# A change to a kernel

A Trainium2 kernel in Tile. Each change is traced through the code before it is run; then its result is given, and at the end why.

## The inputs

From the reference program:

~~~python
D_MODEL = 1024
BATCH = 1
SEQ = 2048
DEPTH = 1
GRID_W = 64
CTX_LEN = 256
N_MIXERS = 3
EPS = 1e-6
D_FF = -(-8 * D_MODEL // (3 * 256)) * 256
D_RNN = (4 * D_MODEL // 3) // 256 * 256
LRU_BLOCK_W = 128
LRU_BLOCKS = D_RNN // LRU_BLOCK_W
LRU_C = 8.0
CONV_W = 4
CONV_LEFT = 2
NA_HEAD_DIM = 64
NA_HEADS = D_MODEL // NA_HEAD_DIM
WIN_ROWS = 8
WIN_COLS = 16
HG_DK = 128
HG_HEADS = D_MODEL // HG_DK
HG_DV = D_MODEL // HG_HEADS
HG_CHUNK = 64
kernel_name = 'hybrid_rglru_natten_hgrn2_prefix_trunk'
_drawn_inputs = setup_inputs
def setup_inputs(seed: int = 0) -> dict:
    key = jax.random.key(seed)
    ks = iter(jax.random.split(key, 32))
    def nrm(shape, scale):
        return scale * jax.random.normal(next(ks), shape, jnp.float32)
    n_a, n_b, n_c = [len(range(kind, DEPTH, N_MIXERS)) for kind in range(N_MIXERS)]
    u = jax.random.uniform(next(ks), (n_a, 2, D_RNN), jnp.float32, 0.9, 0.999)
    s = u ** (1.0 / LRU_C)
    inp = {}
    inp['x'] = nrm((BATCH, SEQ, D_MODEL), 1.0)
    inp['c'] = nrm((BATCH, D_MODEL), 1.0)
    inp['ctx'] = nrm((BATCH, CTX_LEN, D_MODEL), 1.0)
    inp['c_ctx'] = nrm((D_MODEL,), 1.0)
    inp['mod_w'] = nrm((DEPTH, D_MODEL, 6 * D_MODEL), D_MODEL ** -0.5)
    inp['mod_b'] = nrm((DEPTH, 6 * D_MODEL), 0.02)
    inp['norm_mix_g'] = 1.0 + nrm((DEPTH, D_MODEL), 0.02)
    inp['norm_ffn_g'] = 1.0 + nrm((DEPTH, D_MODEL), 0.02)
    inp['ffn_w_gu'] = nrm((DEPTH, D_MODEL, 2 * D_FF), D_MODEL ** -0.5)
    inp['ffn_w_down'] = nrm((DEPTH, D_FF, D_MODEL), D_FF ** -0.5)
    inp['lru_w_in'] = nrm((n_a, D_MODEL, 2 * D_RNN), D_MODEL ** -0.5)
    inp['lru_conv_w'] = nrm((n_a, CONV_W, D_RNN), CONV_W ** -0.5)
    inp['lru_conv_b'] = nrm((n_a, D_RNN), 0.02)
    inp['lru_gate_w'] = nrm((n_a, 2, 2, LRU_BLOCKS, LRU_BLOCK_W, LRU_BLOCK_W), LRU_BLOCK_W ** -0.5)
    inp['lru_gate_b'] = nrm((n_a, 2, 2, D_RNN), 0.02)
    inp['lru_lambda'] = jnp.log(s) - jnp.log1p(-s)
    inp['lru_w_out'] = nrm((n_a, D_RNN, D_MODEL), D_RNN ** -0.5)
    inp['na_w_qkv'] = nrm((n_b, D_MODEL, 3 * D_MODEL), D_MODEL ** -0.5)
    inp['na_q_norm_g'] = 1.0 + nrm((n_b, NA_HEAD_DIM), 0.02)
    inp['na_k_norm_g'] = 1.0 + nrm((n_b, NA_HEAD_DIM), 0.02)
    inp['na_rpb'] = nrm((n_b, NA_HEADS, 2 * WIN_ROWS - 1, 2 * WIN_COLS - 1), 0.05)
    inp['na_w_o'] = nrm((n_b, D_MODEL, D_MODEL), D_MODEL ** -0.5)
    inp['hg_w_in'] = nrm((n_c, D_MODEL, 5 * D_MODEL), D_MODEL ** -0.5)
    inp['hg_lb_logits'] = nrm((DEPTH, D_MODEL), 0.1)
    inp['hg_norm_g'] = 1.0 + nrm((n_c, HG_DV), 0.02)
    inp['hg_w_o'] = nrm((n_c, D_MODEL, D_MODEL), D_MODEL ** -0.5)
    return inp
def setup_inputs(seed=0):
    import zlib
    import numpy as np
    out = dict(_drawn_inputs(seed))
    spreads = {}
    factors = {'ctx': 3.35, 'norm_mix_g': 3.055, 'norm_ffn_g': 8.0, 'lru_gate_b': 8.0}
    for name, (base, spread) in spreads.items():
        noise = np.random.default_rng([zlib.crc32(name.encode()), seed]).standard_normal(out[name].shape)
        drawn = base * np.exp(spread * noise) if base else spread * noise
        out[name] = __import__('jax').numpy.asarray(drawn.astype(out[name].dtype))
    for name, factor in factors.items():
        out[name] = (out[name] * factor).astype(out[name].dtype)
    return out
~~~

## The kernel

This version passes the check below. Parts that the changes do not touch are left out, as marked.

~~~python
import concourse.bass as bass
import concourse.tile as tile
from concourse import mybir
from concourse.masks import make_identity
F32 = mybir.dt.float32
F32R = mybir.dt.float32r
I32 = mybir.dt.int32
AF = mybir.ActivationFunctionType
ALU = mybir.AluOpType
PSUM = bass.MemoryType.PSUM
P = 128
D = 1024
KD = D // P
R = 1280
NB = R // P
FF = 2816
NF = FF // P
T = 2048
C = 512
NC_ = T // C
S = 2 * C
TC = 256
TX = TC + 2
EPS = 1e-6
LRU_C = 8.0
LD = 10
EV = 6
OPS = 6
RAWS = 4
WS = 9
class ByTag:
    def __init__(self, pools, groups):
        self.pool = {t: p for p, g in zip(pools, groups) for t in g}
    def tile(self, shape, dtype, *, tag, **kw):
        return self.pool[tag].tile(shape, dtype, tag=tag, **kw)
class Trunk:
    def __init__(self, tc, io):
        self.tc, self.nc, self.io = tc, tc.nc, io
        self.last_table = self.after = None
        self.manual = False
    def table(self, ins):
        if self.last_table is not None and not self.manual:
            self.behind(ins, self.last_table)
        self.last_table = ins.ins.name
        return ins
    def behind(self, ins, name):
        self.tc.add_manual_dep(
            ins.ins, name, mybir.DependencyInfo(mybir.DependencyClass.NoSync, mybir.DependencyReason.DATA),
            reason="order within a queue")
    def act(self, out, in_, func, bias=0.0, scale=1.0):
        return self.table(self.nc.scalar.activation(out, in_, func, bias=bias, scale=scale))
    def parts(self, raw, name, n=2 * C):
        nc = self.nc
        t = self.wp.tile([P, 2, n], F32R, tag="op", name=f"op_{name}", bufs=OPS)
        nc.scalar.copy(t[:, 0, :], raw)
        nc.vector.tensor_tensor(out=t[:, 1, :], in0=raw, in1=t[:, 0, :].bitcast(F32), op=ALU.subtract)
        return t
    def raw(self, src, name):
        t = self.wp.tile([P, 2 * C], F32, tag="raw", name=f"raw_{name}", bufs=RAWS)[:, : src.shape[-1]]
        dma = self.nc.sync.dma_start(t, src)
        self.last_raw = dma.ins.name
        if self.after:
            self.behind(dma, self.after)
        return t
    def unit(self, src, name, whole=False):
        with self.tc.high_priority(offset=self.w_off):
            raw = self.raw(src, name)
            t = self.parts(raw, name, src.shape[-1])
        return t if whole else (t[:, 0, :], t[:, 1, :])
    def mm3(self, ps, w, x, first, last, shared=False):
        mm = self.nc.tensor.matmul
        ins = mm(ps, w[0], x[0], start=first, stop=False, skip_group_check=shared)
        mm(ps, w[0], x[1], start=False, stop=False, skip_group_check=shared)
        mm(ps, w[1], x[0], start=False, stop=last, skip_group_check=shared)
        return ins
    def bank(self, name, n=C):
        if self.first:
            return self.pair(name)[:, :n]
        return self.pp.tile([P, C], F32, tag="ps", name=name, bufs=8)[:, :n]
    def rstd_of(self, ss, name):
        nc = self.nc
        n = ss.shape[-1]
        sm = lambda s, dt=F32: self.sp.tile([P, n], dt, tag=f"rs_{s}{n}", name=f"{name}_{s}", bufs=2)
# ... lines 84 to 88 left out
        for _ in range(3):
# ... lines 90 to 94 left out
    def spread(self, y, name):
        nc = self.nc
        n = y.shape[-1]
        diag = self.sp.tile([P, n, P], F32, tag="diag", name=f"{name}_diag", bufs=1)
        nc.vector.tensor_tensor(
            out=diag, in0=self.ident.unsqueeze(1).broadcast_to((P, n, P)),
            in1=y.unsqueeze(2).broadcast_to((P, n, P)), op=ALU.mult)
        ps = self.bank(f"{name}_bc", n * P)
        nc.tensor.matmul(ps, self.ones, diag.rearrange("p n t -> p (n t)"), start=True, stop=True)
        return ps
    def bc_sbuf(self, ps, name):
        n = ps.shape[-1]
        bc = self.sp.tile([P, C], F32, tag="bc", name=f"bc{name}", bufs=2)[:, :n]
        self.nc.scalar.copy(bc, ps)
        return bc
    def load(self, key, shape):
        t = self.cp.tile(list(shape), F32, name=f"c_{key}")
        self.nc.sync.dma_start(t, self.io[key])
        return t
    def constants(self):
        nc, cp = self.nc, self.cp
        self.ident = cp.tile([P, P], F32, name="ident")
        make_identity(nc, self.ident)
        self.ones = cp.tile([P, P], F32, name="ones")
# ... lines 119 to 121 left out
        self.g_mix = self.load("g_mix", (P, KD))
        self.lam = self.load("lam", (P, 2 * NB))
        self.sc = cp.tile([P, KD, 2], F32, name="silu_c")
        self.act(self.sc, cc, AF.Silu)
        self.mb1 = cp.tile([P, 48], F32, name="mod_b1")
        nc.vector.tensor_scalar_add(self.mb1, self.mod_b, 1.0)
    def constants_rest(self):
        cp = self.cp
        self.g_ffn = self.load("g_ffn", (P, KD))
        self.conv_w = self.load("conv_w", (P, NB, 4))
        self.conv_b = self.load("conv_b", (P, NB))
        self.gate_b = self.load("gate_b", (P, 2, 2, NB))
        self.state = cp.tile([P, 2, NB], F32, name="state")
        self.halo = cp.tile([P, NB, 4], F32, name="halo")
    def decay(self):
        nc, cp, lam = self.nc, self.cp, self.lam
        v = nc.vector
        t = lambda s: cp.tile([P, 2 * NB], F32, name=f"sp_{s}")
# ... lines 140 to 154 left out
        self.c_a = cp.tile([P, 2, NB], F32, name="c_a")
        self.c_t = cp.tile([P, 2, NB], F32, name="c_t")
        v.tensor_scalar_mul(self.c_a.rearrange("p d n -> p (d n)"), p, -LRU_C)
        v.tensor_scalar_mul(self.c_t.rearrange("p d n -> p (d n)"), p, 0.5 * LRU_C)
    def silu_row(self):
        self.sc_row = self.te.tile([P, D], F32, tag="row", name="silu_row", bufs=1)
        for q in range(2):
            row = self.spread(self.sc[:, 4 * q : 4 * q + 4, 0], f"silu{q}")
            self.nc.vector.tensor_copy(self.sc_row[:, q * C : (q + 1) * C], row)
    def mod_operands(self):
        nc = self.nc
        z = self.cp.tile([P, KD, 4], F32, name="mod_z")
        nc.vector.memset(z, 0.0)
        nc.vector.tensor_copy(z[:, :, 0:2], self.sc)
        st = self.cp.tile([P, KD, 4], F32R, name="mod_st")
        nc.vector.tensor_copy(st, z)
        nc.vector.tensor_tensor(out=st[:, :, 2:4], in0=self.sc, in1=st[:, :, 0:2].bitcast(F32), op=ALU.subtract)
        sel = self.cp.tile([P, 2], F32, name="sel")
        nc.vector.tensor_tensor(out=sel, in0=self.ident[:, 0:2], in1=self.ident[:, 2:4], op=ALU.add)
        self.mod_z, self.mod_st, self.sel = z, st, sel
    def mod_load(self, q):
        ts = []
        for half in range(2):
            t = self.hp.tile([P, KD // 2, C], F32, tag="hx", name=f"modf{q}_{half}", bufs=KD)
            self.nc.sync.dma_start(t, self.io["mod_f"][q, half])
            ts.append(t)
        return ts
    def mod_split(self, ts, q):
        return [self.parts(ts[1][:, 2 * j : 2 * j + 2, :].rearrange("p a c -> p (a c)"), f"modf{q}_{j}")
                for j in range(2)]
    def mod_quarter(self, q, ts, hl):
# ... lines 186 to 189 left out
        for k in range(4, KD):
            for w in range(2):
                x = hl[(k - 4) // 2][:, w, (k % 2) * C : (k % 2 + 1) * C]
                nc.tensor.matmul(ps, self.mod_st[:, k, :], x, start=False, stop=(k == KD - 1 and w == 1))
        rows = self.wp.tile([P, S], F32, tag="raw", name=f"mod_rows{q}", bufs=RAWS)[:4, :C]
        nc.scalar.copy(rows, ps)
# ... lines 196 to 200 left out
    def mod_apply(self, q, pc):
        v = self.nc.vector
        kb, part = (q // 2) * 4, q % 2
        ks = slice(kb, kb + 4)
        wide = lambda t: t.unsqueeze(2).broadcast_to((P, 4, 2))
        if part == 0:
            v.tensor_tensor(out=self.B[:, ks, :], in0=pc, in1=wide(self.mod_b[:, ks]), op=ALU.add)
        else:
            v.tensor_tensor(out=self.A[:, ks, :], in0=pc, in1=wide(self.mb1[:, KD + kb : KD + kb + 4]), op=ALU.add)
            v.tensor_tensor(out=self.A[:, ks, :], in0=self.A[:, ks, :], in1=wide(self.g_mix[:, ks]), op=ALU.mult)
    def mod_rest(self, m):
        nc = self.nc
        if m == 2 * KD:
            self.modv = self.cp.tile([P, 32], F32, name="modv")
        raw = self.wp.tile([P, D], F32, tag="raw", name=f"raw_mod{m}", bufs=RAWS)
        nc.sync.dma_start(raw, self.io["mod_t"][m])
        j = m - 2 * KD
        nc.vector.scalar_tensor_tensor(out=raw, in0=raw, scalar=1.0, in1=self.sc_row, op0=ALU.mult, op1=ALU.mult,
                                       accum_out=self.modv[:, j : j + 1])
        if m % KD == KD - 1:
            part = self.modv[:, j - KD + 1 : j + 1]
            nc.vector.tensor_tensor(out=part, in0=part, in1=self.mod_b[:, m - KD + 1 : m + 1], op=ALU.add)
        if m == 5 * KD - 1:
            self.A2 = self.cp.tile([P, KD], F32, name="A_ffn")
            nc.vector.scalar_tensor_tensor(out=self.A2, in0=self.modv[:, 16:24], scalar=1.0,
                                           in1=self.g_ffn, op0=ALU.add, op1=ALU.mult)
    def token_stats(self, t0, j, n, name):
        nc = self.nc
        xt = self.wp.tile([P, D], F32, tag="raw", name=f"xtok{name}{j}", bufs=RAWS)
        nc.sync.dma_start(xt, self.io["x"][t0 + j * P : t0 + (j + 1) * P])
        if j == 0:
            self.ss = self.cp.tile([P, n], F32, name=f"ss_{name}")
        nc.scalar.activation(xt, xt, AF.Square, accum_out=self.ss[:, j : j + 1])
        return self.rstd_of(self.ss, f"rstd_{name}") if j == n - 1 else None
    def column_stats(self, xs, n, name):
        nc = self.nc
        acc = self.wp.tile([P, S], F32, tag="raw", name=f"acc_{name}", bufs=RAWS)[:, :n]
        for k, x in enumerate(xs):
            if k == 0:
                nc.scalar.activation(acc, x, AF.Square)
            else:
                sq = self.wp.tile([P, S], F32, tag="raw", name=f"sq_{name}{k}", bufs=RAWS)[:, :n]
                nc.scalar.activation(sq, x, AF.Square)
                nc.vector.tensor_tensor(out=acc, in0=acc, in1=sq, op=ALU.add)
        return acc
    def context_extra(self, xc, bc):
        v = self.nc.vector
        for h, t in enumerate(xc):
            x = t[:, :, TC:]
            ks = slice(4 * h, 4 * h + 4)
            wide = lambda c: c[:, ks, 0:1].broadcast_to((P, 4, 2))
            v.tensor_tensor(out=x, in0=x, in1=bc.unsqueeze(1).broadcast_to((P, 4, 2)), op=ALU.mult)
            v.tensor_tensor(out=x, in0=x, in1=wide(self.A), op=ALU.mult)
            v.tensor_tensor(out=x, in0=x, in1=wide(self.B), op=ALU.add)
    def apply(self, items):
        v = self.nc.vector
        def scale(x, bc, a, b, h, l):
            v.scalar_tensor_tensor(out=x, in0=x, scalar=a, in1=bc, op0=ALU.mult, op1=ALU.mult)
        scale(*items[0])
        for i, (x, bc, a, b, h, l) in enumerate(items):
            self.nc.scalar.activation(h, x, AF.Identity, bias=b, scale=1.0)
            if i + 1 < len(items):
                scale(*items[i + 1])
            v.scalar_tensor_tensor(out=l, in0=x, scalar=b, in1=h.bitcast(F32), op0=ALU.add, op1=ALU.subtract)
    def apply_context(self, xc, bc):
        nc = self.nc
        ts = [self.hp.tile([P, 2, 2, TX], F32R, tag="hc", name=f"hc{j}", bufs=4) for j in range(KD // 2)]
        self.context_extra(xc, bc[:, 3 * P - 2 : 3 * P])
        for j, t in enumerate(ts):
            nc.scalar.copy(t[:, :, 0, TC:], xc[j // 2][:, 2 * j % 4 : 2 * j % 4 + 2, TC:])
        self.apply([(xc[k // 4][:, k % 4, :TC], bc[:, :TC], self.A[:, k, 1:2], self.B[:, k, 1:2],
                     ts[k // 2][:, k % 2, 0, :TC], ts[k // 2][:, k % 2, 1, :TC]) for k in range(KD)])
        for j, t in enumerate(ts):
            x = xc[j // 2][:, 2 * j % 4 : 2 * j % 4 + 2, TC:]
            nc.vector.tensor_tensor(out=t[:, :, 1, TC:], in0=x, in1=t[:, :, 0, TC:].bitcast(F32), op=ALU.subtract)
        self.hc = [(ts[k // 2][:, k % 2, 0, :], ts[k // 2][:, k % 2, 1, :]) for k in range(KD)]
    def hx_tiles(self, s):
        ts = [self.hp.tile([P, 2, S], F32R, tag="hx", name=f"hx{s}_{k}", bufs=KD) for k in range(KD)]
        return [(t[:, 0, :], t[:, 1, :]) for t in ts]
    def row_diag(self, y, name):
        n = y.shape[-1]
        t = self.wp.tile([P, S], F32, tag="raw", name=f"{name}_diag", bufs=RAWS)[:, : n * P]
        self.nc.vector.tensor_tensor(
            out=t.rearrange("p (n t) -> p n t", n=n), in0=self.ident.unsqueeze(1).broadcast_to((P, n, P)),
            in1=y.unsqueeze(2).broadcast_to((P, n, P)), op=ALU.mult)
        return t
    def row_bc(self, diag, name):
        n = diag.shape[-1]
        row = self.te.tile([P, S], F32, tag="bc1", name=f"bc{name}", bufs=1)[:, :n]
        ps = self.pair(f"{name}_bc")
        for a in range(0, n, C):
            self.nc.tensor.matmul(ps[:, a : a + C], self.ones, diag[:, a : a + C], start=True, stop=True)
        self.nc.scalar.copy(row, ps[:, :n])
        return row
    def pair(self, name):
        return self.pp.tile([P, S], F32, tag="p2", name=name, bufs=4)
    def project(self, s, ps, w, halves=(0, 1), ctx=None):
        for k in range(KD):
            ws = slice(k * P, (k + 1) * P)
            wk = (w[0][:, ws], w[1][:, ws])
            if ctx:
                mm = self.mm3(ps, wk, ctx[k], k == 0, k == KD - 1)
            for q in () if ctx else halves:
                qs = slice(q * C, (q + 1) * C)
                h, l = self.hx[s][k]
                mm = self.mm3(ps[:, qs], wk, (h[:, qs], l[:, qs]), k == 0, k == KD - 1)
        return mm
    def rec_unit(self, s, n, w):
        psc = None
        if s == 0:
            psc = self.pair(f"ps_recc_{n}")[:, :TX]
        ps = self.pair(f"ps_rec{s}_{n}")
        if s == 0:
            self.project(s, ps, w, (0,))
            self.project(s, psc, w, ctx=self.hc)
            self.project(s, ps, w, (1,))
        else:
            self.project(s, ps, w)
        return ps, psc
    def taps(self, u, ps, n, L, head):
        nc = self.nc
        cw, cb = self.conv_w[:, n], self.conv_b[:, n : n + 1]
        v = nc.vector
        if head is None:
            v.tensor_scalar(out=u[:, 0:4], in0=self.ones[:, 0:4], scalar1=cb, scalar2=None, op0=ALU.mult)
        else:
            v.tensor_copy(u[:, 0:4], head)
        nc.scalar.activation(u[:, 4 : 4 + L], ps, AF.Identity, bias=cb, scale=cw[:, 0:1])
        for i in range(1, 4):
            part = u[:, 4 - i : 4 - i + L]
            v.scalar_tensor_tensor(out=part, in0=ps, scalar=cw[:, i : i + 1], in1=part, op0=ALU.mult, op1=ALU.add)
    def u_parts(self, t, u):
        self.nc.scalar.copy(t[:, 0, :], u)
        self.nc.vector.tensor_tensor(out=t[:, 1, :], in0=u, in1=t[:, 0, :].bitcast(F32), op=ALU.subtract)
        return t
    def conv(self, s, n, ps, psc):
        v = self.nc.vector
        U = dict(s=s, n=n)
        if s == 0:
            uc = self.tp.tile([P, TC + 4], F32, tag="uc", name=f"uc_{n}", bufs=3)
            self.taps(uc, psc[:, :TC], n, TC, None)
            U["uc"] = uc[:, 2 : 2 + TC]
        u = self.te.tile([P, S + 4], F32, tag="u", name=f"u{s}_{n}", bufs=2)
        self.taps(u, ps, n, S, None if s == 0 else self.halo[:, n, :])
        if s == 0:
            last = u[:, S + 1 : S + 2]
            v.scalar_tensor_tensor(out=last, in0=psc[:, TC : TC + 1], scalar=self.conv_w[:, n, 3:4], in1=last,
                                   op0=ALU.mult, op1=ALU.add)
            v.tensor_copy(self.halo[:, n, :], u[:, S : S + 4])
        U["u"] = u[:, 2 : 2 + S]
        return U
    def conv_parts(self, U):
        s, n = U["s"], U["n"]
        if s == 0:
            cu = self.tp.tile([P, 2, TC], F32R, tag="cu", name=f"cu_{n}", bufs=2)
            U["cp"] = self.u_parts(cu, U["uc"])
        hl = self.wp.tile([P, 2, S], F32R, tag="op", name=f"uhl{s}_{n}", bufs=OPS)
        U["p"] = self.u_parts(hl, U["u"])
    def gate_unit(self, s, n, w):
        ps = self.pair(f"ps_gate{s}_{n}")
        self.project(s, ps, w)
        return ps
    def gate_out(self, s, n, ps):
        nc = self.nc
        if s == 1:
            g = self.hp.tile([P, S], F32, tag="hc", name=f"g{s}_{n}", bufs=4)
            self.act(g, ps, AF.Gelu_apprx_tanh)
            self.gel[n] = g
        else:
            g = self.wtile(f"g{s}_{n}")
            nc.scalar.copy(g, ps)
            nc.sync.dma_start(self.d_g[n], g)
    def wtile(self, name):
        return self.tp.tile([P, S], F32, tag="w", name=name, bufs=WS)
    def ctile(self, name):
        return self.tp.tile([P, 2, TC], F32, tag="cw", name=name, bufs=4)
    def z_unit(self, U, gw):
        nc = self.nc
        s, n = U["s"], U["n"]
        part = lambda t, a, b: (t[:, 0, a:b], t[:, 1, a:b])
        wg = lambda d, q: part(gw, (2 * d + q) * P, (2 * d + q + 1) * P)
        bias = lambda d, q: self.gate_b[:, d, q, n : n + 1]
        U["r"], U["i"] = [], []
        if s == 0:
            rc, ic = self.ctile(f"rc{n}"), self.ctile(f"ic{n}")
            psc = self.pair(f"ps_zc{n}").rearrange("p (d q t) -> p d q t", d=2, q=2)
            for d in range(2):
                for q in (1, 0):
                    self.mm3(psc[:, d, q, :], wg(d, q), part(U["cp"], 0, TC), q == 1, q == 0, shared=True)
            for d in range(2):
                for q, dst in ((1, ic), (0, rc)):
                    self.act(dst[:, d, :], psc[:, d, q, :], AF.Sigmoid, bias=bias(d, q))
            U["rc"], U["ic"] = rc, ic
        for d in range(2):
            r, i = self.wtile(f"r{s}_{n}_{d}"), self.wtile(f"i{s}_{n}_{d}")
            for q, dst in ((1, i), (0, r)):
                ps = self.pair(f"ps_z{s}_{n}_{d}{q}")
                for h in range(2):
                    self.mm3(ps[:, h * C : (h + 1) * C], wg(d, q), part(U["p"], h * C, (h + 1) * C), True, True)
                self.act(dst, ps, AF.Sigmoid, bias=bias(d, q))
            U["r"].append(r)
            U["i"].append(i)
    def z_inputs(self, U):
        nc = self.nc
        s, n = U["s"], U["n"]
        if s == 0:
            uc = U["uc"].unsqueeze(1).broadcast_to((P, 2, TC))
            nc.vector.tensor_tensor(out=U["ic"], in0=U["ic"], in1=uc, op=ALU.mult)
        for d in range(2):
            nc.vector.tensor_tensor(out=U["i"][d], in0=U["i"][d], in1=U["u"], op=ALU.mult)
        if s == 0:
            nc.sync.dma_start(self.d_ab[n][:, 0], U["r"][1])
            nc.sync.dma_start(self.d_ab[n][:, 1], U["i"][1])
    def scan_exp(self, U):
        s, n = U["s"], U["n"]
        ca, ct = (lambda d: self.c_a[:, d, n : n + 1]), (lambda d: self.c_t[:, d, n : n + 1])
        if s == 0:
            U["ac"] = self.ctile(f"ac{n}")
            for d in range(2):
                self.act(U["ac"][:, d, :], U["rc"][:, d, :], AF.Exp, scale=ca(d))
                self.act(U["rc"][:, d, :], U["rc"][:, d, :], AF.Tanh, scale=ct(d))
        U["a"] = [self.wtile(f"a{s}_{n}_{d}") for d in range(1 + s)]
        for d, a in enumerate(U["a"]):
            self.act(a, U["r"][d], AF.Exp, scale=ca(d))
            self.act(U["r"][d], U["r"][d], AF.Tanh, scale=ct(d))
    def scan_root(self, U):
        if U["s"] == 0:
            self.act(U["rc"], U["rc"], AF.Sqrt)
        for d in range(len(U["a"])):
            self.act(U["r"][d], U["r"][d], AF.Sqrt)
    def inflow(self, a, r, i):
        v = self.nc.vector
        v.scalar_tensor_tensor(out=r, in0=a, scalar=1.0, in1=r, op0=ALU.add, op1=ALU.mult)
        v.tensor_tensor(out=r, in0=r, in1=i, op=ALU.mult)
    def scan_context(self, U):
        v = self.nc.vector
        n, a, r, i = U["n"], U["ac"], U["rc"], U["ic"]
        self.inflow(a, r, i)
        for d in range(2):
            step = 1 - 2 * d
            v.tensor_tensor_scan(out=i[:, d, ::step], data0=a[:, d, ::step], data1=r[:, d, ::step], initial=0.0,
                                 op0=ALU.mult, op1=ALU.add)
            end = (TC - 1) * (1 - d)
            v.tensor_copy(self.state[:, d, n : n + 1], i[:, d, end : end + 1])
    def scan(self, U, d):
        nc = self.nc
        v = nc.vector
        s, n, a, r, i = U["s"], U["n"], U["a"][d], U["r"][d], U["i"][d]
        self.inflow(a, r, i)
        step, st = 1 - 2 * d, self.state[:, d, n : n + 1]
        v.tensor_tensor_scan(out=i[:, ::step], data0=a[:, ::step], data1=r[:, ::step], initial=st,
                             op0=ALU.mult, op1=ALU.add)
        if s == 0 or d == 1:
            end = (S - 1) * (1 - d)
            v.tensor_copy(st, i[:, end : end + 1])
        if s == 0:
            nc.sync.dma_start(self.d_hf[n], i)
    def rg_unit(self, n):
        nc = self.nc
        (f, b), g = self.rec.pop(n), self.gel.pop(n)
        nc.vector.tensor_tensor(out=f, in0=f, in1=b, op=ALU.add)
        nc.vector.tensor_tensor(out=f, in0=f, in1=g, op=ALU.mult)
        for q in range(2):
            nc.sync.dma_start(self.d_rg[2 + q][n // 2][:, n % 2, :], f[:, q * C : (q + 1) * C])
    def sweep1(self):
        nc, io = self.nc, self.io
        self.d_g = [self.dp.tile([P, S], F32, name=f"d_g{n}") for n in range(NB)]
        self.d_hf = [self.dp.tile([P, S], F32, name=f"d_hf{n}") for n in range(NB)]
        self.d_ab = [self.dp.tile([P, 2, S], F32, name=f"d_ab{n}") for n in range(NB)]
        self.d_rg = [[self.dp.tile([P, 2, C], F32, name=f"d_rg{c}_{n}") for n in range(NB // 2)] for c in range(NC_)]
        self.d_act = [[self.dp.tile([P, 2, C], F32, name=f"d_act{c}_{f}") for f in range(NF // 2)] for c in range(NC_)]
        self.d_x1 = [self.dp.tile([P, KD, C], F32, name=f"d_x1{c}") for c in range(NC_)]
        self.rec, self.gel, self.hx = {}, {}, {}
        blocks = [(s, n) for s in range(2) for n in range(NB)]
        order = {mybir.EngineType.PE, mybir.EngineType.Activation, mybir.EngineType.DVE}
        with self.tc.manual_schedule(engines=order):
            self.manual = True
            self.w_off = 0
            W, U0 = self.begin(blocks)
            self.w_off = 150
            self.blocks(blocks, W, U0)
            self.manual = False
    def fetch(self, W, kind, blocks, m):
        if m < len(blocks):
            src = self.io[dict(r="w_rec", g="w_gate", z="gate_w")[kind]][blocks[m][1]]
            W[kind, m] = self.unit(src, f"{kind}{m}", whole=kind == "z")
    def begin(self, blocks):
        nc, io = self.nc, self.io
        W = {}
        self.constants()
        mod = {0: self.mod_load(0)}
        xc = []
        for h in range(2):
            t = self.te.tile([P, 4, TX], F32, tag="u", name=f"xc{h}", bufs=2)
            nc.sync.dma_start(t, io["ctx_t"][:, 4 * h : 4 * h + 4, :])
            xc.append(t)
        mod[1] = self.mod_load(1)
        x0 = [self.wtile(f"x0_{k}") for k in range(KD)]
        for k in range(KD):
            nc.sync.dma_start(x0[k][:, :C], io["x_t"][0][:, k, :C])
        self.A = self.cp.tile([P, KD, 2], F32, name="A_mix")
        self.B = self.cp.tile([P, KD, 2], F32, name="B_mix")
        raw_r = self.raw(io["w_rec"][0], "r0")
        mod[2] = self.mod_load(2)
        mod[3] = self.mod_load(3)
        self.constants_rest()
        a, b = (lambda k: self.A[:, k, 0:1]), (lambda k: self.B[:, k, 0:1])
        first, second = slice(0, C), slice(C, S)
        self.mod_operands()
        self.silu_row()
        pm, hl = {}, {}
        hl[0] = self.mod_split(mod[0], 0)
        pm[0] = self.mod_quarter(0, mod[0], hl[0])
        acc = [self.column_stats([xc[k // 4][:, k % 4, :] for k in range(KD)], TX, "c")]
        hl[1] = self.mod_split(mod[1], 1)
        pm[1] = self.mod_quarter(1, mod[1], hl[1])
        self.decay()
        for q in range(2):
            self.mod_apply(q, pm[q])
        acc.append(self.column_stats([x0[k][:, :C] for k in range(KD)], C, "x"))
        ss = self.bank("ss_a")[:, :7]
        for i, (s, t0) in enumerate([(0, 0), (0, P), (0, TX - P)] + [(1, j * P) for j in range(4)]):
            nc.tensor.matmul(ss[:, i : i + 1], acc[s][:, t0 : t0 + P], self.ones[:, :1],
                             start=(i == 0), stop=(i == 6), skip_group_check=True)
        y = self.rstd_of(ss, "rstd_a")
        W["r", 0] = self.parts(raw_r, "r0")
        hl[2] = self.mod_split(mod[2], 2)
        diag = self.row_diag(y[:, 3:], "n1_0")
        pm[2] = self.mod_quarter(2, mod[2], hl[2])
        bc0 = self.row_bc(diag, "n1_0")
        bcc = self.bc_sbuf(self.spread(y[:, :3], "n1_c"), "n1_c")
        hx = self.hx[0] = self.hx_tiles(0)
        item = lambda k, cols, bc: (x0[k][:, cols], bc, a(k), b(k), hx[k][0][:, cols], hx[k][1][:, cols])
        self.apply([item(k, first, bc0) for k in range(4)])
        hl[3] = self.mod_split(mod[3], 3)
        pm[3] = self.mod_quarter(3, mod[3], hl[3])
        for q in (2, 3):
            self.mod_apply(q, pm[q])
        for k in range(4):
            y = self.token_stats(C, k, 4, "b")
        self.apply([item(k, first, bc0) for k in range(4, KD)])
        for k in range(KD):
            nc.sync.dma_start(x0[k][:, second], io["x_t"][0][:, k, second])
        self.fetch(W, "g", blocks, 0)
        t = W.pop(("r", 0))
        wr, wg = (t[:, 0, :], t[:, 1, :]), W.pop(("g", 0))
        pr, pg = self.pair("ps_rec0_0"), self.pair("ps_gate0_0")
        self.project(0, pr, wr, (0,))
        diag = self.row_diag(y, "n1_1")
        self.project(0, pg, wg, (0,))
        bc1 = self.row_bc(diag, "n1_1")
        self.apply_context(xc, bcc)
        psc = self.pair("ps_recc_0")[:, :TX]
        self.project(0, psc, wr, ctx=self.hc)
        self.apply([item(k, second, bc1) for k in range(KD)])
        self.project(0, pr, wr, (1,))
        self.project(0, pg, wg, (1,))
        self.fetch(W, "r", blocks, 1)
        U0 = self.conv(0, 0, pr, psc)
        self.conv_parts(U0)
        self.gate_out(0, 0, pg)
        return W, U0
    def blocks(self, blocks, W, U0):
        nc = self.nc
        M = len(blocks)
        rest = list(range(2 * KD, 6 * KD))
        U = {0: U0}
        turn = NB - 2
        def fetch(kind, m):
            self.fetch(W, kind, blocks, m)
        def modulation(n):
            for _ in range(n):
                if rest:
                    self.mod_rest(rest.pop(0))
        def rec(m):
            ps, psc = self.rec_unit(*blocks[m], W.pop(("r", m)))
            U[m] = self.conv(*blocks[m], ps, psc)
        def gate(m):
            return self.gate_unit(*blocks[m], W.pop(("g", m)))
        def z(m):
            self.z_unit(U[m], W.pop(("z", m)))
        for m in range(M + 1):
            p = m - 1 if m > 0 else None
            fetch("z", m)
            fetch("r", m + 2)
            if m == turn:
                diag = self.row_diag(y, "n1_2")
            else:
                modulation(2)
            if p is not None:
                self.scan_exp(U[p])
            if m + 1 < M and m + 1 != NB:
                rec(m + 1)
            if m == turn:
                row = self.row_bc(diag, "n1_2")
                xr = [self.hp.tile([P, S], F32, tag="hc", name=f"xr{k}", bufs=4) for k in range(4)]
                for k in range(4):
                    nc.sync.dma_start(xr[k], self.io["x_t"][1][:, k, :])
            if p is not None:
                self.scan_root(U[p])
                if U[p]["s"] == 0:
                    self.scan_context(U[p])
                self.scan(U[p], 0)
            if m != turn:
                modulation(2)
            if m + 1 < M and m + 1 != NB:
                self.conv_parts(U[m + 1])
            fetch("g", m + 1)
            if m < S // P:
                y = self.token_stats(S, m, S // P, "n")
            if p is not None and U[p]["s"] == 1:
                self.scan(U[p], 1)
                self.rec[U[p]["n"]] = U[p]["i"]
                self.rg_unit(U[p]["n"])
            if p is not None:
                del U[p]
            if m == turn:
                self.turn(gate, m, blocks, row, xr)
                z(m)
                self.z_inputs(U[m])
            elif m == turn + 1:
                z(m)
                self.z_inputs(U[m])
                rec(m + 1)
                self.conv_parts(U[m + 1])
            elif m < M:
                if m > 0:
                    self.gate_out(*blocks[m], gate(m))
                z(m)
                self.z_inputs(U[m])
    def turn(self, gate, m, blocks, row, xr):
        nc = self.nc
        v = nc.vector
        pg = gate(m)
        for k in range(4, KD):
            t = self.wtile(f"xr{k}")
            nc.sync.dma_start(t, self.io["x_t"][1][:, k, :])
            xr.append(t)
        scale = lambda k: v.scalar_tensor_tensor(
            out=xr[k], in0=xr[k], scalar=self.A[:, k, 0:1], in1=row, op0=ALU.mult, op1=ALU.mult)
        for k in range(4):
            scale(k)
        self.gate_out(*blocks[m], pg)
        pg = gate(m + 1)
        hx = self.hx[1] = self.hx_tiles(1)
        for k in range(KD):
            h, l = hx[k]
            b = self.B[:, k, 0:1]
            nc.scalar.activation(h, xr[k], AF.Identity, bias=b, scale=1.0)
            v.scalar_tensor_tensor(out=l, in0=xr[k], scalar=b, in1=h.bitcast(F32), op0=ALU.add, op1=ALU.subtract)
            if k + 4 < KD:
                scale(k + 4)
        self.gate_out(*blocks[m + 1], pg)
    def back_load(self, c, n):
        nc = self.nc
        cs = slice(c * C, (c + 1) * C)
        t = {k: self.tile2("ld", f"{k}{c}_{n}") for k in ("br", "bi", "bh", "bg", "ba")}
        srcs = (self.d_ab[n][:, 0], self.d_ab[n][:, 1], self.d_hf[n], self.d_g[n])
        for k, src in zip(("br", "bi", "bh", "bg"), srcs):
            self.behind(nc.sync.dma_start(t[k], src[:, cs]), self.last_raw)
        return t
    def back_units(self, c, ns):
        units = [(n, self.back_load(c, n)) for n in ns]
        for step in range(3):
            self.back_tables(units, step)
        self.back(c, units)
    def back_tables(self, units, step):
        act = self.act
        for n, t in units:
            if step == 0:
                act(t["bg"], t["bg"], AF.Gelu_apprx_tanh)
            elif step == 1:
                act(t["ba"], t["br"], AF.Exp, scale=self.c_a[:, 1, n : n + 1])
                act(t["br"], t["br"], AF.Tanh, scale=self.c_t[:, 1, n : n + 1])
            else:
                act(t["br"], t["br"], AF.Sqrt)
    def back(self, c, units):
        nc = self.nc
        for n, t in units:
            a, r, i, hf, g = (t[k] for k in ("ba", "br", "bi", "bh", "bg"))
            nc.vector.scalar_tensor_tensor(out=r, in0=a, scalar=1.0, in1=r, op0=ALU.add, op1=ALU.mult)
            nc.vector.tensor_tensor(out=r, in0=r, in1=i, op=ALU.mult)
            st = self.state[:, 1, n : n + 1]
            nc.vector.tensor_tensor_scan(out=i[:, ::-1], data0=a[:, ::-1], data1=r[:, ::-1],
                                         initial=st, op0=ALU.mult, op1=ALU.add)
            if c > 0:
                nc.vector.tensor_copy(st, i[:, 0:1])
            nc.vector.tensor_tensor(out=hf, in0=hf, in1=i, op=ALU.add)
            nc.vector.tensor_tensor(out=hf, in0=hf, in1=g, op=ALU.mult)
            nc.sync.dma_start(self.d_rg[c][n // 2][:, n % 2, :], hf)
    def rg_last(self, n, g):
        nc = self.nc
        t = self.rec.get(n)
        if t is None:
            t = self.te.tile([P, C], F32, tag="xr", name=f"rec_{n}", bufs=3)
            nc.sync.dma_start(t, self.d_rec[n])
        nc.vector.tensor_tensor(out=g, in0=t, in1=g, op=ALU.mult)
        nc.sync.dma_start(self.d_rg[NC_ - 1][n // 2][:, n % 2, :], g)
    def tile2(self, tag, name):
        return self.tp.tile([P, C], F32, tag=tag, name=name, bufs=dict(ld=LD, e=EV, acc=2)[tag])
    def rows(self, ps, w_src, x_srcs, name, after=None):
        m = len(w_src)
        for j in range(m):
            w = self.unit(w_src[j], f"w{name}_{j}")
            for q, x_src in enumerate(x_srcs):
                x = self.unit(x_src[j].rearrange("p a t -> p (a t)"), f"x{name}_{j}_{q}")
                for i in range(4):
                    for a in range(2):
                        ws, xs = slice(a * C + i * P, a * C + (i + 1) * P), slice(a * C, (a + 1) * C)
                        self.mm3(ps[q][i], (w[0][:, ws], w[1][:, ws]), (x[0][:, xs], x[1][:, xs]),
                                 j == a == 0, j == m - 1 and a == 1)
            if after:
                after(j)
    def w_out(self, s):
        nc = self.nc
        acc = [self.tile2("acc", f"acc{c}") for c in s]
        for dg in range(2):
            ps = [[self.bank(f"ps_wo{c}_{dg}{i}") for i in range(4)] for c in s]
            self.rows(ps, [self.io["w_out"][dg, j] for j in range(NB // 2)], [self.d_rg[c] for c in s], f"o{s[0]}_{dg}")
            for q, c in enumerate(s):
                for i in range(4):
                    d = 4 * dg + i
                    x1 = self.tile2("ld", f"x1_{c}_{d}")
                    nc.sync.dma_start(x1, self.io["x_t"][c // 2][:, d, (c % 2) * C : (c % 2 + 1) * C])
                    nc.vector.scalar_tensor_tensor(out=x1, in0=ps[q][i], scalar=self.modv[:, d : d + 1], in1=x1,
                                                   op0=ALU.mult, op1=ALU.add)
                    nc.sync.dma_start(self.d_x1[c][:, d, :], x1)
                    if d == 0:
                        nc.scalar.activation(acc[q], x1, AF.Square)
                    else:
                        sq = self.tile2("e", f"sq{c}_{d}")
                        nc.scalar.activation(sq, x1, AF.Square)
                        nc.vector.tensor_tensor(out=acc[q], in0=acc[q], in1=sq, op=ALU.add)
        return acc
    def norm2_bc(self, c, acc):
        nc = self.nc
        n = C // P
        ps = self.bank(f"ss_ps{c}")[:, :n]
        for j in range(n):
            nc.tensor.matmul(ps[:, j : j + 1], acc[:, j * P : (j + 1) * P], self.ones[:, :1],
                             start=(j == 0), stop=(j == n - 1), skip_group_check=True)
        y = self.rstd_of(ps, f"rstd2_{c}")
        return self.bc_sbuf(self.spread(y, f"n2_{c}"), f"n2_{c}")
    def combos(self, s, k, bc):
        nc = self.nc
        v = nc.vector
        sh = lambda j: self.modv[:, 8 + j : 9 + j]
        if k == 0:
            self.shd = self.cp.tile([P, 4], F32, name=f"shd{s[0]}")
            v.tensor_tensor(out=self.shd, in0=self.modv[:, 12:16], in1=self.modv[:, 8:12], op=ALU.subtract)
        x = {}
        for r in range(2):
            for q in range(2):
                j = k + 4 * r
                t = self.tile2("ld", f"x1n_{s[q]}_{j}")
                nc.sync.dma_start(t, self.d_x1[s[q]][:, j, :])
                v.scalar_tensor_tensor(out=t, in0=t, scalar=self.A2[:, j : j + 1], in1=bc[q],
                                       op0=ALU.mult, op1=ALU.mult)
                x[r, q] = t
        T = []
        def part(i, src, bias=None):
            t = self.hp.tile([P, 2, C], F32R, tag="T", name=f"T{s[0]}_{k}_{i}", bufs=28)
            h, l = t[:, 0, :], t[:, 1, :]
            if bias is None:
                nc.scalar.copy(h, src)
                v.tensor_tensor(out=l, in0=src, in1=h.bitcast(F32), op=ALU.subtract)
            else:
                nc.scalar.activation(h, src, AF.Identity, bias=bias, scale=1.0)
                v.scalar_tensor_tensor(out=l, in0=src, scalar=bias, in1=h.bitcast(F32),
                                       op0=ALU.add, op1=ALU.subtract)
            T.append(t)
# ... lines 772 to 786 left out
    def up_weights(self, s, f):
        v = self.nc.vector
        tag = f"{s[0]}_{f}"
        with self.tc.high_priority(offset=self.w_off):
            a = self.raw(self.io["gu"][f, 0], f"ga{tag}")
            b = self.raw(self.io["gu"][f, 1], f"gb{tag}")
            sums = self.wp.tile([P, 2 * C], F32, tag="raw", name=f"s12_{tag}", bufs=RAWS)
            s4 = self.wp.tile([P, C], F32, tag="raw", name=f"s4_{tag}", bufs=RAWS)
# ... lines 795 to 804 left out
    def up(self, s, T, hook):
        nc = self.nc
        v = nc.vector
        def product(ps, A, i, first):
            for k in range(4):
                ks = slice(k * P, (k + 1) * P)
                x = T[k][i]
                self.mm3(ps, (A[i][0][:, ks], A[i][1][:, ks]), (x[:, 0, :], x[:, 1, :]),
                         first and k == 0, k == 3, shared=True)
        def add(t, ps):
            v.tensor_tensor(out=t, in0=ps, in1=t, op=ALU.add)
        A, banks = {}, {}
        def begin(f):
            A[f] = self.up_weights(s, f)
            banks[f] = self.bank(f"ps_be{s[0]}_{f}")
            product(banks[f], A[f], 0, True)
# ... lines 821 to 849 left out
    def down(self, c, after=None):
        nc, io = self.nc, self.io
        for dg in range(2):
            ps = [self.bank(f"ps_dn{c}_{dg}{i}") for i in range(4)]
            self.rows([ps], [io["down"][dg, j] for j in range(NF // 2)], [self.d_act[c]], f"d{c}_{dg}",
                      (lambda j: after(dg, j)) if after else None)
            for i in range(4):
                d = 4 * dg + i
# ... lines 858 to 862 left out
    def sweep2(self):
        supers = [(c, c - 1) for c in range(NC_ - 1, 0, -2)]
        bc, T = {}, {}
        def prepare(s, k):
            T.setdefault(s, {})[k] = self.combos(s, k, [bc[c] for c in s])
# ... lines 868 to 870 left out
        for k in range(4):
            prepare(s, k)
        todo = [(c, m) for c in supers[1] for m in range(NB // 2)]
        def beside_up(f):
            if f % 2 == 0 and todo:
                c, m = todo.pop(0)
                self.back_units(c, (2 * m, 2 * m + 1))
# ... lines 878 to 880 left out
        def beside_down(dg, j):
            if dg == 0 and j in (1, 2):
                bc[s2[j - 1]] = self.norm2_bc(s2[j - 1], accs[j - 1])
            step = dg * (NF // 2) + j
            if step >= 4 and step % 4 == 0 and step // 4 <= 4:
                prepare(s2, step // 4 - 1)
        self.down(s[0], beside_down)
# ... lines 888 to 891 left out
    def run(self):
        tc = self.tc
        with (
            tc.tile_pool(name="cp", bufs=1) as self.cp,
            tc.tile_pool(name="sp", bufs=2) as self.sp,
            tc.tile_pool(name="dp", bufs=1, space=bass.MemoryType.DRAM) as self.dp,
            tc.tile_pool(name="wp", bufs=1) as self.wp,
        ):
            with (
                tc.tile_pool(name="pp1", bufs=1, space=PSUM) as self.pp,
                tc.tile_pool(name="s1a", bufs=1) as pa,
                tc.tile_pool(name="s1b", bufs=1) as pb,
                tc.tile_pool(name="s1c", bufs=1) as pc,
            ):
                groups = (("hx",), ("hc", "w", "cw", "cu", "uc"), ("u", "row", "bc1"))
                self.te = self.tp = self.hp = ByTag((pa, pb, pc), groups)
                self.first = True
                self.w_off = 0
                self.sweep1()
            self.w_off = 200
            with (
                tc.tile_pool(name="pp2", bufs=1, space=PSUM, reuse_waits="tile") as self.pp,
                tc.tile_pool(name="T", bufs=1, reuse_waits="tile") as self.hp,
                tc.tile_pool(name="t2", bufs=1, reuse_waits="tile") as self.tp,
# ... lines 916 to 918 left out
def kernel(**inputs):
# ... lines 920 to 929 left out
    def wrow(a):
        m = a.shape[0] // P
        return a.reshape(m // 2, 2, P, 2, C).transpose(3, 0, 2, 1, 4).reshape(2, m // 2, P, 2 * C)
    arrays = {
        "x": x,
        "x_t": tm(x, S),
        "ctx_t": np.concatenate([tm(v["ctx"][0], TC)[0], tm(x, S)[1][:, :, :2]], axis=2),
        "cc": np.stack([cols(v["c"][0]), cols(v["c_ctx"])], axis=2),
        "mod_f": v["mod_w"][0][:, : 2 * D].reshape(2, KD // 2, P, 2, 2, C).transpose(4, 3, 0, 2, 1, 5)
# ... lines 939 to 944 left out
        "w_rec": wcol(w_in[:, R:]),
        "gate_w": v["lru_gate_w"][0].transpose(2, 3, 0, 1, 4).reshape(NB, P, 4 * P),
        "conv_w": v["lru_conv_w"][0].reshape(4, NB, P).transpose(2, 1, 0),
        "conv_b": cols(v["lru_conv_b"][0]),
        "gate_b": v["lru_gate_b"][0].reshape(2, 2, NB, P).transpose(3, 0, 1, 2),
        "lam": cols(v["lru_lambda"][0].reshape(-1)),
        "w_out": wrow(v["lru_w_out"][0]),
# ... lines 952 to 956 left out
    io = {k: nc.dram_tensor(f"in_{k}", a.shape, F32, kind="ExternalInput").ap() for k, a in arrays.items()}
    io["out"] = nc.dram_tensor("out_t", (NC_, P, KD, C), F32, kind="ExternalOutput").ap()
# ... lines 959 to 964 left out
~~~

## The check

Each version is built for the chip and then run in the instruction-level simulator with its race detector on. The run must end, and the outputs must be finite and agree with the reference within bounds. A version can fail by a data race, a semaphore race, a deadlock, NaN or inf, wrong values, a read of memory that it has not written, or a refusal by the build. The simulator fills memory that was never written with NaN and refuses most reads of bytes that still belong to an earlier tile. Tile gives a tile its slot at its first write; tiles of one tag take their slots in the order in which the code first writes them, while other ready work may be reordered; a deadlock over slots is found when the kernel is built. The race detector takes semaphore waits and drains, with what follows from them, as order. Queue order serves between TensorE's matmuls and transposes, except in the row-tile case below; on another engine it does not order a compute instruction's write after an earlier compute instruction's read, whatever the distance. It also counts as data races, when nothing orders them, two engines on one PSUM bank and 32-partition quadrant, reads included; two matmuls from different row tiles of one tiling mode into one bank and quadrant; and two Pool instructions in which different Q7 cores both read or both write the same 16 partitions, the cores being counted from each operand's start partition. A wait on an engine's compute instruction covers its earlier compute instructions. Most reads of SBUF or PSUM bytes last written under another tensor's name are refused, padding included.

## Change 1, to the kernel above

~~~diff
--- before.py
+++ after.py
@@ -419,7 +419,10 @@
             for d in range(2):
                 self.act(U["ac"][:, d, :], U["rc"][:, d, :], AF.Exp, scale=ca(d))
                 self.act(U["rc"][:, d, :], U["rc"][:, d, :], AF.Tanh, scale=ct(d))
-        U["a"] = [self.wtile(f"a{s}_{n}_{d}") for d in range(1 + s)]
+        if s == 0:
+            U["a"] = [self.wtile(f"a{s}_{n}")]
+        else:
+            U["a"] = [self.hp.tile([P, S], F32, tag="hc", name=f"a{s}_{n}_{d}", bufs=4) for d in range(2)]
         for d, a in enumerate(U["a"]):
             self.act(a, U["r"][d], AF.Exp, scale=ca(d))
             self.act(U["r"][d], U["r"][d], AF.Tanh, scale=ct(d))
@@ -581,15 +584,22 @@
             self.z_unit(U[m], W.pop(("z", m)))
         for m in range(M + 1):
             p = m - 1 if m > 0 else None
-            fetch("z", m)
-            fetch("r", m + 2)
+            if m in (turn + 1, M - 1):
+                z(m)
+                self.z_inputs(U[m])
+            else:
+                fetch("z", m)
             if m == turn:
+                fetch("g", m + 1)
                 diag = self.row_diag(y, "n1_2")
             else:
+                if m == turn + 1:
+                    fetch("r", m + 1)
+                fetch("r", m + 2)
                 modulation(2)
             if p is not None:
                 self.scan_exp(U[p])
-            if m + 1 < M and m + 1 != NB:
+            if m + 1 < M:
                 rec(m + 1)
             if m == turn:
                 row = self.row_bc(diag, "n1_2")
@@ -603,9 +613,12 @@
                 self.scan(U[p], 0)
             if m != turn:
                 modulation(2)
-            if m + 1 < M and m + 1 != NB:
+            if m + 1 < M:
                 self.conv_parts(U[m + 1])
-            fetch("g", m + 1)
+            if m in (turn, M - 2):
+                fetch("z", m + 1)
+            if m != turn:
+                fetch("g", m + 1)
             if m < S // P:
                 y = self.token_stats(S, m, S // P, "n")
             if p is not None and U[p]["s"] == 1:
@@ -618,12 +631,9 @@
                 self.turn(gate, m, blocks, row, xr)
                 z(m)
                 self.z_inputs(U[m])
-            elif m == turn + 1:
-                z(m)
-                self.z_inputs(U[m])
-                rec(m + 1)
-                self.conv_parts(U[m + 1])
-            elif m < M:
+            elif m == M - 1:
+                self.gate_out(*blocks[m], gate(m))
+            elif m < M and m != turn + 1:
                 if m > 0:
                     self.gate_out(*blocks[m], gate(m))
                 z(m)
~~~

### Trace

1. The diff, hunk by hunk.
 - `scan_exp`: the `a` tiles of s=1 blocks move from tag "w" (9 slots) to tag "hc" (4 slots). Those of s=0 stay in "w".
 - Loop head: for m in (turn+1, M-1) = (9, 19), `z(m)` and `z_inputs` run first instead of `fetch("z", m)`. At m=8, `fetch("g", 9)` comes early and no "r" is fetched. At m=9, r10 and r11 are fetched. This touches tags "op", "raw", "w", "cw" and "p2".
 - `rec(m + 1)` loses its exception for m+1 == NB, so `rec(10)` runs at m=9 in the usual place.
 - `conv_parts` loses the same exception. z9 and z19 are fetched at m=8 and m=18. The usual "g" fetch is skipped at m=8.
 - Loop tail: the m=9 branch is gone, and m=19 keeps only `gate_out`.

2. Is every weight fetched before its pop? With NB=10 and M=20, turn=8.
 - r9 is fetched at m=7 and popped by `rec(9)` at m=8. r10 is fetched at m=9 just before `rec(10)`, and r11 follows it.
 - g8 comes from m=7, and g9 is fetched at m=8 before `turn` calls `gate(m + 1)`. g10 comes from m=9.
 - z8 comes from the head of m=8. z9 comes from m=8 and is popped at the head of m=9. z19 comes from m=18.
 No key is missing and none is fetched twice.

3. Does `rec(10)` read data that exists? It needs `self.hx[1]`, written in `turn` at m=8, and `self.halo[:, 0, :]`, written by `conv(0, 0, ...)`. Both writes precede it in the code, and Tile tracks the dependencies.
 `y` for `row_diag` at m=8 comes from `token_stats` at m=7. Modulation does 4 pieces per trip and finishes its 32 at m=7, so no piece is lost.

4. Does tag "op" (`OPS = 6`) ever need seven tiles?
 - A normal trip starts with r(m+1), u(m), g(m) live and adds z and r, making 5. `rec` frees one, then u(m+1) and g(m+1) bring it to 6.
 - m=8: r9, u8, g8, then z8 and g9 make 5. r9 is freed, then u9 and z9 make 6. The gates and `z(8)` free four, leaving u9 and z9.
 - m=9: `z(9)` frees both. r10 and r11 make 2, `rec(10)` frees one, and u10 and g10 leave 3, the normal start.
 - m=18: r19, u18, g18, z18 make 4. `rec` frees one, then u19, z19 and g19 make 6.
 Six slots suffice on every trip.

5. Does tag "w" (`WS = 9`) hold with `z(9)` ahead of the scan of block 8?
 - Write order from the turn: xr4..xr7, g8, g9, four tiles of r/i for block 8, four for block 9, then a8.
 - At a8 the r/i tiles make at most 8 live, and a8 is then at most the ninth. g9 is free once its DMA to `self.d_g[n]` has finished.
 - At m=19, U18 and U19 hold 8 and no `a` tile joins them, since those are now in "hc".
 Nine slots suffice.

6. Does tag "hc" (4 slots) carry the s=1 `a` tiles? xr0..xr3 end in `turn`. Then the order is g10, a10_0, a10_1, g11, a11_0, a11_1 (numbered by m). g11 is written after block 10's scans and `rg_unit`. a11_0 at m=12 reuses a slot whose readers ended at m=11. At most three tiles are live together.
 An `a` tile takes 4096 bytes per partition, while the tag's largest is 2·2·258·4 = 4128. The tag does not grow.

7. Tag "cw" also belongs to `z_unit` and `scan_exp`: `return self.tp.tile([P, 2, TC], F32, tag="cw", name=name, bufs=4)`. Does it cope with two s=0 blocks past z and not yet scanned?
 - `z_unit` for s=0 has `rc, ic = self.ctile(f"rc{n}"), self.ctile(f"ic{n}")`. `scan_exp` has `U["ac"] = self.ctile(f"ac{n}")`. So each s=0 block uses three tiles.
 - Ordinary trip, m=5: `scan_exp(U[4])` writes ac4 with rc4 and ic4 live, making 3. `scan_context(U[4])` ends all three. `z(5)` then writes rc5 and ic5. The peak is 3 of 4.
 - m=8: ac7 with rc7 and ic7, ended by `scan_context(U[7])`. At the tail `z(8)` writes rc8 and ic8, so 2 are live.
 - m=9: p=8. The head runs `z(9)` for block (0, 9), where s=0, writing rc9 and ic9. Now 4 are live and the tag is full. Next `scan_exp(U[8])` asks for ac8 by `self.act(U["ac"][:, d, :], U["rc"][:, d, :], AF.Exp, scale=ca(d))`, a fifth tile.

8. Could any of those four be released before ac8 is written?
 - rc8: its Tanh in `scan_exp`, its Sqrt in `scan_root` and `self.inflow(a, r, i)` in `scan_context` all come later in the code. That `inflow` reads `a = U["ac"]`, which is ac8 itself.
 - ic8: read by the same `inflow`, then overwritten by the context scan and read by the state copy. All of these follow ac8.
 - rc9 and ic9: their last uses are in `scan_context(U[9])`, called at m=10.
 So ac8 waits for a slot, and every release lies behind ac8, directly or in code order.

9. Could the scheduler avoid this by ordering ac8 ahead of rc9 or ic9? Tiles of one tag are first written in code order, and rc9 and ic9 now precede ac8. The block also runs under `manual_schedule(engines=order)` with Activation among the engines, and the first write of all five tiles is an Activation instruction.
 In the old code `z(9)` ran at the tail of m=9, after `scan_context(U[8])` had freed its tiles. The move removes exactly that release.
 The pair at the end, m=18 and 19, has s=1 and takes no "cw" tile, so it does not repeat the fault.

10. Remaining places. cu9 is written at m=8 beside cu8, which fits its two buffers. uc8 and uc9 fit in three. PSUM pairs of `z(9)` are each drained by an Activation read in the same order, and the ps tiles of `rec(10)` by its own taps. No hunk gives an operand a new kind of memory or engine.

11. Weighing. Weights, "op", "w" and "hc" balance. The "cw" tag needs five tiles live in four slots at m=9, on every schedule and without relying on an unseen line. Such a wait over slots is found when the kernel is built, before any value is computed. The forecast is a deadlock over the slot for `ac8`.

Verdict before the run: it deadlocks (chance of passing: 3 in 100).

### Result

The version deadlocked.

~~~text
DeadlockException: Deadlock detected!
Tile ac8_3229 (needed by I-3230, InstActivation from kernel.py::51) is waiting for a slot of tag 'cw' of pool 's1b' (bufs=4); all of that tag's slots are held by ic8_3100, ic9_3160, rc8_3099, rc9_3159.
Tile raw_z11_3496 (needed by I-3497, InstDMACopy from kernel.py::60) is waiting for a slot of tag 'raw' of pool 'wp' (bufs=4); all of that tag's slots are held by raw_g10_3308, raw_g11_3402, raw_r12_3318, raw_z10_3313.
If the tiles on a line above must be live at the same time, raise bufs= for their tag or give some of them another tag.
  line 969, in kernel: with tile.TileContext(nc, schedule_with_timeline_sim=True) as tc:
~~~

## Trying a fix

Steps 7 to 9 found this: `ac8` waits at the four `cw` slots held by rc8, ic8, rc9 and ic9. The `raw_z11` line follows, since the split copies of the queued weights stand behind `ac8`. The repair can supply `ac8` alone with another slot; `hc` is idle there.

~~~diff
--- before.py
+++ after.py
@@ -416,5 +416,8 @@
         ca, ct = (lambda d: self.c_a[:, d, n : n + 1]), (lambda d: self.c_t[:, d, n : n + 1])
         if s == 0:
-            U["ac"] = self.ctile(f"ac{n}")
+            if n == NB - 2:
+                U["ac"] = self.hp.tile([P, 2, TC], F32, tag="hc", name=f"ac{n}", bufs=4)
+            else:
+                U["ac"] = self.ctile(f"ac{n}")
             for d in range(2):
                 self.act(U["ac"][:, d, :], U["rc"][:, d, :], AF.Exp, scale=ca(d))
~~~

With `ac8` in `hc`, `cw` peaks at four. The tiles xr0 to xr3 are last read in `turn`, before `ac8`, and `g10` comes after it, so `hc` keeps free slots. The tile needs 2048 of 4128 bytes, so no pool grows. The risk is a hidden second fault: `w` reaches at most nine with a8, and `op` reaches six. Both counts close with releases earlier in the code. Chance of passing: 86 in 100.

The patched version passed the check.

The run confirms that `ac8` was the only tile short of a slot: with it in `hc` the build completes and the values agree. The patched version was not run on a chip. The patch cures the fault and keeps the whole change. `ac8` now depends on the last use of an earlier `hc` tile. Five buffers for `cw` would take 2048 more bytes per partition, which no run tested.

## Why change 1 failed

The rule that decides the case stands under "The check": tiles of one tag are first written in the order in which the code writes them, and a deadlock over slots is found when the kernel is built. Before the change these lines were protected by their order: `z(9)` stood at the tail of its trip, behind `scan_context(U[8])`.

On a chip. The build stops while the instructions are being ordered, so no program exists and nothing reaches a chip.

The trace in hindsight. The forecast was right, and for the reported cause. Step 7 decided it by its count of the tag, step 8 closed every release, and step 9 excluded reordering and named the release that the move removed. These three hold.

Step 1 lists "raw" as touched, but no later step counts it, and the message's second line concerns that tag. The patched version differs from the failing one only in where ac8 lives. Its run therefore shows that the slots of "op", "w" and "hc" suffice as steps 4 to 6 say, with ac8 added to "hc" from `scan_exp(U[8])` to `scan_context(U[8])` in trip 9, and that the "raw" line was no separate fault.

To carry over. When a change moves one block's producer stage ahead of the previous block's consumer stage, recount every tag that both stages draw from at that trip, including tiles the consumer allocates late. If every slot is held when the late tile is first written, and no holder can be released before that write, the tag needs a further slot, a tile needs another tag, or a release must again come first in the code.
